# A change to a kernel

A Trainium2 kernel in raw Bass. Each change is traced through the code before it is run; then its result is given, and at the end why.

## The inputs

From the reference program:

~~~python
D_MODEL = 1024
BATCH = 1
SEQ = 128
DEPTH = 2
DEC_BATCH = 1
DEC_SEQ = 512
PAST_LEN = 128
GRID_W = 64
HEAD_DIM = 64
N_HEADS = D_MODEL // HEAD_DIM
H_RET = N_HEADS // 2
H_NA = N_HEADS - H_RET
RET_DK = HEAD_DIM
RET_DV = HEAD_DIM
RET_CHUNK = 128
WIN_R = 8
WIN_C = 16
NA_QB = 16
NA_KBW = NA_QB + WIN_C
NA_NCB = GRID_W // NA_QB
MLA_HEADS = N_HEADS
MLA_Q_LORA = 384
MLA_KV_LORA = 256
MLA_NOPE = 64
MLA_ROPE = 32
MLA_V = 64
MLA_SCALE = (MLA_NOPE + MLA_ROPE) ** -0.5
ROPE_BASE = 10000.0
D_FF = 4 * D_MODEL
Q_BLOCK = 128
N_A_LAYERS = (DEPTH + 1) // 2
N_C_LAYERS = DEPTH // 2
EPS = 1e-6
NEG_INF = -1e30
AC_IN = 2 * H_RET * RET_DK + 2 * H_RET * RET_DV + 3 * H_NA * HEAD_DIM
AC_OUT = H_RET * RET_DV + H_NA * HEAD_DIM
C_IN = MLA_Q_LORA + MLA_KV_LORA + MLA_ROPE
kernel_name = 'hybrid_retention_na_mla_flow_step'
~~~

The reference program's inputs, by name, type and shape:

~~~text
x_prompt: float32 [1, 128, 1024]
x_sample: float32 [1, 512, 1024]
state_ret_fwd: float32 [1, 1, 8, 64, 64]
state_ret_bwd: float32 [1, 1, 8, 64, 64]
cache_na_k: float32 [1, 1, 8, 128, 64]
cache_na_v: float32 [1, 1, 8, 128, 64]
cache_mla_ckv: float32 [1, 1, 128, 256]
cache_mla_kpe: float32 [1, 1, 128, 32]
c: float32 [1, 1024]
c_ctx: float32 [1024]
w_ada: float32 [2, 1024, 6144]
b_ada: float32 [2, 6144]
norm_gains: float32 [2, 4, 1024]
w_mlp_in: float32 [2, 1024, 4096]
w_mlp_out: float32 [2, 4096, 1024]
w_in_ac: float32 [1, 1024, 3584]
w_out_ac: float32 [1, 1024, 1024]
ret_decay_fwd: float32 [1, 8]
ret_decay_bwd: float32 [1, 8]
na_rpb: float32 [1, 8, 15, 31]
w_in_c: float32 [1, 1024, 672]
mla_q_norm: float32 [1, 384]
mla_kv_norm: float32 [1, 256]
w_uq: float32 [1, 384, 1536]
w_uk: float32 [1, 256, 1024]
w_uv: float32 [1, 256, 1024]
w_out_c: float32 [1, 1024, 1024]
~~~

## The kernel

This version passes the check below. Parts that the changes do not touch are left out, as marked.

~~~python
from contextlib import ExitStack
import concourse.bass as bass
from concourse import mybir
F32 = mybir.dt.float32
F32R = mybir.dt.float32r
ALU = mybir.AluOpType
ACT = mybir.ActivationFunctionType
AX = mybir.AxisListType
P = 128
D = 1024
KD = D // P
TL, TC = 512, 128
T = TL + TC
NP = 128
HALF = T // 2
ROWS, GRID_W = 8, 64
BLK = P // ROWS
NB = TL // P
# ... lines 19 to 22 left out
NKEY = KW * ROWS
RPB_R, RPB_C = 15, 31
KQ, KKV = 3, 2
ROPE = 32
DFF = 4096
CH = 8
NCH = DFF // (CH * P)
EPS = 1e-6
MLA_SCALE = 96 ** -0.5
LN2 = 0.6931471805599453
LOWEST = -3.0e38
STAGE = 4
PIECE = 1024
SHIFT1, SCALE1, GATE1, SHIFT2, SCALE2, GATE2 = range(6)
A1, G1, A2, G2 = range(4)
ROW_GAIN, ROW_C, ROW_CTX, ROW_QN, ROW_KVN, VROWS = 0, 64, 72, 80, 83, 85
NORMS = (("in0", KD), ("y0a", KD), ("in0m", KD), ("y0m", KD), ("in1", KD), ("cq", KQ), ("ckv", KKV),
         ("y1a", KD), ("in1m", KD), ("y1m", KD))
# ... lines 41 to 44 left out
def first_of(table):
    out, at = {}, 0
# ... lines 47 to 54 left out
    for _, n, who in UNITS:
# ... lines 56 to 59 left out
            out.append((a if "a" in w else 0, d if "d" in w else 0))
    return out
# ... lines 62 to 67 stand in the diff
MOD_NO = {"in0": 0, "in0m": 1, "in1": 2, "in1m": 3}
N_NA = NH * (NB + 1)
N_MLA = NH_MLA * (NB + 1)
ADA_W = 256
N_ADA = 2 * 6 * D // ADA_W
ADA_RING = 3
ADA_SPLIT = 13
FIRST_KEY = (0, 64, 192, 256)
SPAN = ((0, TL), (TL, T))
def build(nc, i, o):
    top = ExitStack()
    with top:
        def sem(name):
            return top.enter_context(nc.semaphore(name))
        def sb(name, shape, dt=F32, stack=top):
            return stack.enter_context(nc.sbuf_tensor(name, shape, dt))
# ... lines 84 to 90 left out
        ps = top.enter_context(nc.psum_tensor("ps", [P, 8, 512], F32))
# ... lines 92 to 94 left out
        def two(ap):
            return ap.rearrange("p (n c) -> p n c", n=2)
        xT = sb("xT", [P, KD, T])
        ident = sb("ident", [P, P])
        ones = sb("ones", [P, P])
        gnb = sb("gnb", [P, P])
        vecT = sb("vecT", [P, VROWS])
        badaT = sb("badaT", [P, 2, 48])
        mod = sb("mod", [P, 2, 48, 2])
        coef = sb("coef", [P, 2, 4, KD, 2])
# ... lines 105 to 110 stand in the diff
        w_hi = sb("w_hi", [P, 2, PIECE], F32R)
        w_lo = sb("w_lo", [P, 2, PIECE], F32R)
        xtok, vrow, brow = lay(0, ("xtok", [P, 5, D], F32), ("vrow", [VROWS, P], F32), ("brow", [96, P], F32))
# ... lines 114 to 124 left out
        bias, mask, bm, kpast, vpast, s32, pA, pTA, smA, nkt, nvs = lay(
# ... lines 126 to 129 left out
        hM_hi, hM_lo, h2_hi, h2_lo, yT, r32, s2 = lay(
            0, ("hM_hi", [P, KD, T], F32R), ("hM_lo", [P, KD, T], F32R), ("h2_hi", [P, CH, T], F32R),
            ("h2_lo", [P, CH, T], F32R), ("yT", [P, KD, T], F32), ("r32", [P, 2, T], F32), ("s2", [P, 2, T], F32))
        qm, km, vm, ck_hi, ck_lo, kmas, rope, ckn = lay(
# ... lines 134 to 143 left out
        decay_in, dist_in = sem("decay_in"), sem("dist_in")
        w_in = [sem(f"w_in{n}") for n in range(STAGE)]
        ret_in, na_in, na_bias_in, mla_in = sem("ret_in"), sem("na_in"), sem("na_bias_in"), sem("mla_in")
        stored = sem("stored")
        w_hi_done, w_lo_done = sem("w_hi_done"), sem("w_lo_done")
        unit_done, act_evac, dve_evac = sem("unit_done"), sem("act_evac"), sem("dve_evac")
# ... lines 150 to 156 stand in the diff
        d_arg, d_exp, e_exp, qe_done = [sem(n) for n in ("d_arg", "d_exp", "e_exp", "qe_done")]
        rs_done, sd_done, ret_done, ret_out = [sem(n) for n in ("rs_done", "sd_done", "ret_done", "ret_out")]
        kd_t, kd_done, fin_done, fin_out = [sem(n) for n in ("kd_t", "kd_done", "fin_done", "fin_out")]
        g_exp, g_done, gn_mm, gn_cen, gn_sq, gn_var, gn_root, gn_done = [
            sem(n) for n in ("g_exp", "g_done", "gn_mm", "gn_cen", "gn_sq", "gn_var", "gn_root", "gn_done")]
# ... lines 162 to 168 left out
        pc_t, pc_out, tok_t, tok_out, kmas_done, km_rope, qrope_done, vm_done, vm_out, km_zero, ctx_rope = [
            sem(n) for n in ("pc_t", "pc_out", "tok_t", "tok_out", "kmas_done", "km_rope", "qrope_done", "vm_done",
                             "vm_out", "km_zero", "ctx_rope")]
        m_s, m_max, m_e, m_p, m_t, m_pt, m_pv, m_out = [
            sem(n) for n in ("m_s", "m_max", "m_e", "m_p", "m_t", "m_pt", "m_pv", "m_out")]
        y_t, y_out = sem("y_t"), sem("y_out")
# ... lines 175 to 177 left out
            def link(self, instruction):
                self.n += 1
                instruction.then_inc(self.sem, 1)
                self.engine.wait_ge(self.sem, self.at + self.n)
# ... lines 182 to 194 left out
        def piece_source(name, j):
# ... lines 196 to 207 left out
            if name.startswith("mlp"):
                layer, c, j = int(name[3]), j // 16, j % 16
                if j < CH:
# ... lines 211 to 216 stand in the diff
                    if name == "in_c" and n - PIECE_AT[name] == 5:
                        return KD * 64
# ... lines 219 to 232 left out
        def act_split(act, n, at=0):
# ... lines 234 to 242 left out
        def dve_split(dve, n, at=0):
            if isinstance(at, int) and n + at >= PIECE_AT["end"]:
                return
            width = piece_width(n)
            dve.wait_ge(w_hi_done, n + 1 + at)
            nc.vector.tensor_tensor(w_lo[:, n % 2, 0:width], stage[:, n % STAGE, 0:width],
                                    w_hi[:, n % 2, 0:width].bitcast(F32), ALU.subtract).then_inc(w_lo_done, 1)
        def load_ada(queue, n):
            src = i["w_ada"][n // (N_ADA // 2)].rearrange("(k p) m -> p k m", p=P)
            c = ADA_W * (n % (N_ADA // 2))
# ... lines 253 to 260 stand in the diff
        def _(sp):
            def load_piece(name, j):
                n = PIECE_AT[name] + j
                src = piece_source(name, j)
                if n >= STAGE:
                    sp.wait_ge(w_lo_done, n - STAGE + 1)
                dst = stage[:, n % STAGE, 0:piece_width(n)].rearrange("p (k m) -> p k m", k=src.shape[1])
                sp.dma_start(dst, src).then_inc(w_in[n % STAGE], 16)
            def load_pieces(name):
                for j in range(dict(PIECES)[name]):
                    load_piece(name, j)
            def load_mlp(layer):
                first = PIECE_AT[f"mlp{layer}"]
                with sp.Fori(0, NCH) as c:
                    for j in range(2 * CH):
                        n = first + j
                        sp.wait_ge(w_lo_done, n - STAGE + 1 + c * (2 * CH))
                        if j < CH:
                            src = mlp_in[layer][:, :, bass.ds(c * (CH * P) + P * j, P)]
# ... lines 280 to 329 left out
            for c in range(BLK):
                for r in range(ROWS):
                    q = ROWS * c + r
                    sp.dma_start(bias[q:q + 1, :, :, c + 1:c + 1 + RPB_C],
                                 rpb[0:1, :, ROWS - 1 - r:2 * ROWS - 1 - r, :]).then_inc(na_bias_in, 16)
            sp.dma_start(o["new_na_v"][0, 0].rearrange("h t d -> t h d"),
                         nv[:, NB, :].rearrange("p (h d) -> p h d", h=NH)).then_inc(stored, 16)
            sp.wait_ge(nk_out, NH)
            sp.dma_start(o["new_na_k"][0, 0].rearrange("h t d -> t h d"), nkt[:]).then_inc(stored, 16)
            for j in range(STAGE, 8):
                load_piece("out0", j)
            load_mlp(0)
            load_pieces("in_c")
            sp.dma_start(pastc[:, 0:256], i["cache_mla_ckv"][0, 0]).then_inc(mla_in, 16)
            sp.dma_start(pastc[:, 256:288], i["cache_mla_kpe"][0, 0]).then_inc(mla_in, 16)
            sp.dma_start(rope[:], i["c_rope"]).then_inc(mla_in, 16)
            load_pieces("uq")
            load_pieces("uk")
            sp.wait_ge(tok_out, 1)
            sp.dma_start(o["new_mla_ckv"][0, 0], tokc[:, 0:256]).then_inc(stored, 16)
            sp.dma_start(o["new_mla_kpe"][0, 0], tokc[:, 256:288]).then_inc(stored, 16)
# ... lines 351 to 363 stand in the diff
            def free_pair(g, at=0):
                if g >= 2:
                    a, d = EVAC[g - 2]
                    if a:
                        pe.wait_ge(act_evac, a + at)
                    if d:
                        pe.wait_ge(dve_evac, d + at)
            def unit(g, n, k_tiles, m, x_hi, x_lo, at=0, half_at=0, ready=None, base=0, wide=None):
                wide = wide or m
                pe.wait_ge(w_lo_done, n + 1 + at)
                free_pair(g, half_at)
                hi, lo = [w[:, n % 2, 0:k_tiles * wide].rearrange("p (k m) -> p k m", k=k_tiles)[:, :, base:base + m]
                          for w in (w_hi, w_lo)]
                for k in range(k_tiles):
                    if ready:
                        ready(k)
                    for s in range(2):
                        out = ps[0:m, 2 * (g % 2) + s, 0:HALF]
                        xh, xl = [x[:, k, s * HALF:(s + 1) * HALF] for x in (x_hi, x_lo)]
                        mm(out, lo[:, k], xh, start=k == 0, stop=False)
# ... lines 384 to 413 stand in the diff
                pe.wait_ge(ada_in[n % ADA_RING], 16 * (n // ADA_RING + 1))
                if n >= 2:
                    pe.wait_ge(modrow_done, n - 1)
                ring = ada_a if n < ADA_SPLIT else ada_b
                for k in range(KD):
                    last = mm(ps[0:2, n % 2, 0:ADA_W], csil[:, k, :], ring[:, n % ADA_RING, k, :],
                              start=k == 0, stop=k == KD - 1)
                last.then_inc(ada_done, 1)
                if n not in (0, 8, ADA_SPLIT):
                    turn_mod(n - 1)
                if n in (7, ADA_SPLIT - 1, N_ADA - 1):
                    turn_mod(n)
            pe.wait_ge(c_ready, 1)
            for n in range(3):
                ada_step(n)
            pe.wait_ge(x_in, 16 * (ROWS + 1))
# ... lines 430 to 445 stand in the diff
                unit(j, j, KD, P, hA_hi, hA_lo, ready=h_ready("in0") if j == 0 else None)
            V_BANKS = (4, 5, 6, 7, 0)
# ... lines 448 to 585 left out
            def project_out(layer):
                name = f"out{layer}"
                for j in range(8):
                    unit(UNIT_AT[name] + j, PIECE_AT[name] + j, KD, P, h2_hi, h2_lo,
                         ready=(lambda k: pe.wait_ge(o_lo_done, KD * layer + k + 1)) if j == 0 else None)
            def mlp(layer):
                g0, n0 = UNIT_AT[f"mlp{layer}"], PIECE_AT[f"mlp{layer}"]
                with pe.Fori(0, NCH) as c:
                    for j in range(2 * CH):
                        if j < CH:
                            ready = h_ready("in0m" if layer == 0 else "in1m") if j == 0 else None
                            unit(g0 + j, n0 + j, KD, P, hM_hi, hM_lo, at=c * (2 * CH), half_at=c * CH, ready=ready)
                        else:
                            ready = (lambda k: pe.wait_ge(h2_lo_done, layer * NCH * CH + k + 1 + c * CH)) \
                                if j == CH else None
                            unit(g0 + j, n0 + j, CH, P, h2_hi, h2_lo, at=c * (2 * CH), half_at=c * CH, ready=ready)
            pe.wait_ge(na_max, N_NA)
# ... lines 603 to 622 stand in the diff
                unit(g0 + h, n0 + h // 2, KQ, P, cq_hi, cq_lo, ready=ready, base=P * (h % 2), wide=2 * P)
            pe.wait_ge(cn_lo, KQ + KKV)
            pe.wait_ge(pc_out, 1)
            for k in range(KKV):
                nc.tensor.transpose(ps[:, 6, P * k:P * (k + 1)], ckn[:, k, TL + NP:T + NP], ident[:])
            nc.tensor.transpose(ps[:, 7, 0:ROPE], cT[0:ROPE, 5, TL:T], ident[0:ROPE, 0:ROPE]).then_inc(tok_t, 1)
            pe.wait_ge(tok_out, 1)
            g0, n0 = UNIT_AT["uk"], PIECE_AT["uk"]
# ... lines 631 to 691 left out
            for t in range(N_MLA + 3):
# ... lines 693 to 695 left out
                    mla_turn(t - 2)
                if t >= 3:
# ... lines 698 to 765 stand in the diff
                kind, m, src = j // 4, j % 4, pair(j)
                if kind == 0:
# ... lines 768 to 773 left out
                elif kind == 3:
                    last = f(two(oT[:, 4 + m, :]), src, ACT.Copy, scale=HD ** -0.5)
                else:
# ... lines 777 to 782 stand in the diff
            act.wait_ge(v_out, 10)
            def ret_copy(h):
# ... lines 785 to 787 left out
                f(oT[rows, h // 2, TL:T], ps[0:64, 7, 0:P], ACT.Copy).then_inc(ret_out, 1)
# ... lines 789 to 800 left out
            for h in range(NH):
                act.wait_ge(fin_done, h + 1)
                f(fin[:, h, :], ps[:, 2 + h % 2, 0:HD], ACT.Copy).then_inc(fin_out, 1)
            act.wait_ge(kd_done, NH)
# ... lines 805 to 812 stand in the diff
                mod_rows(n)
                if n + ADA_RING < N_ADA:
# ... lines 815 to 851 left out
            def mlp(layer):
                g0, n0 = UNIT_AT[f"mlp{layer}"], PIECE_AT[f"mlp{layer}"]
                base = layer * NCH * CH
                def chunk(c):
                    at, half = c * (2 * CH), c * CH
                    for j in range(2 * CH):
                        act_split(act, n0 + j + 1, at)
                        if j < CH:
                            act.wait_ge(unit_done, g0 + j + 1 + at)
                            if not isinstance(c, int) or base + j - 1 + half > 0:
                                act.wait_ge(h2_lo_done, base + j - 1 + half)
# ... lines 863 to 883 stand in the diff
                act_split(act, n + 1)
# ... lines 885 to 901 stand in the diff
                f(ck_hi[:, k, :], ckn[:, k, :], ACT.Copy).then_inc(cn_hi, 1)
            f(kmas[96:P, TL + NP:T + NP], cT[0:ROPE, 5, TL:T], ACT.Copy).then_inc(km_rope, 1)
# ... lines 904 to 941 left out
            def mla_copy(t):
# ... lines 943 to 946 left out
                src = ps[:, 4:6, :].rearrange("p n c -> p (n c)")
# ... lines 948 to 956 left out
            for k in range(KD):
                for s in range(2):
                    rows = slice(64 * s, 64 * s + 64)
                    last = f(h2_hi[rows, k, :], qm[rows, 2 * k + s, :], ACT.Copy)
# ... lines 961 to 1004 stand in the diff
                    last.then_inc(h_full, 1)
                    if beside:
                        beside(k)
# ... lines 1008 to 1014 stand in the diff
                last.then_inc(mod_out, 1)
                which = {SCALE1: A1, GATE1: G1, SCALE2: A2, GATE2: G2}.get(c // 4)
                if c % 4 == 3 and which is not None:
                    dve.wait_ge(mod_out, n + 1)
                    part = c // 4
                    for g in range(2):
                        gain = vecT[:, ROW_GAIN + 32 * layer + 8 * which:ROW_GAIN + 32 * layer + 8 * which + 8]
                        m = mod[:, layer, 8 * part:8 * part + 8, g]
                        last = stt(coef[:, layer, which, :, g], m, 1.0 if which in (A1, A2) else 0.0, gain,
# ... lines 1024 to 1038 stand in the diff
            ts(w, w, 1e-30, None, ALU.max).then_inc(decay_arg, 1)
            ts(big, y, 0.5, None, ALU.is_gt)
            link(ts(y, y, 0.5, None, ALU.min))
# ... lines 1042 to 1054 left out
            link(tt(out, ln, s, ALU.add))
            for s_ in range(2):
                last = ts(kdec[:, s_, :], out[:, 8 * s_:8 * s_ + 8], kpos[:, s_:s_ + 1], None, ALU.mult)
# ... lines 1058 to 1080 stand in the diff
                if part:
                    for n in range(25, 29):
                        dve_split(dve, n)
# ... lines 1084 to 1117 left out
            for h in range(NH):
# ... lines 1119 to 1122 left out
                for s_ in range(2):
                    last = ts(kd[:, h % 2, HD * s_:HD * (s_ + 1)], ps[:, h % 2, c:c + HD], kdec[:, s_, h:h + 1], None,
# ... lines 1125 to 1138 stand in the diff
                m = s // 2
                if s % 2 == 0:
# ... lines 1141 to 1224 left out
            add_residual("y0a", 0, G1)
            modulate("in0m", 0, A2, SHIFT2)
# ... lines 1227 to 1246 stand in the diff
            dve.wait_ge(act_evac, EVAC[UNIT_AT["in_c"] + 5][0])
            tt(rt[0:ROPE, 0, :], cT[0:ROPE, 5, 0:TL], rope[0:ROPE, :], ALU.mult)
            link(tt(rt[0:ROPE, 1, :], cT[ROPE:64, 5, 0:TL], rope[ROPE:64, :], ALU.mult))
            tt(kmas[64:96, 0:TL], rt[0:ROPE, 0, :], rt[0:ROPE, 1, :], ALU.add).then_inc(km_rope, 1)
# ... lines 1251 to 1303 left out
            add_residual("y1m", 1, G2)
        @block.gpsimd
# ... lines 1306 to 1321 stand in the diff
                    sub(lo[:, k, :], nt[:, k % 2, :], hi[:, k, :].bitcast(F32), ALU.subtract).then_inc(h_lo_done, 1)
            low_parts("in0", hA_hi, hA_lo)
            pool.wait_ge(stored, 32)
# ... lines 1325 to 1330 left out
            for n in range(8 * 4):
# ... lines 1332 to 1335 left out
                sub(bm[:, n % 2, 0:NKEY].rearrange("p (c r) -> p c r", r=ROWS),
                    bias[:, h, :, u:u + KW].rearrange("p r c -> p c r"),
                    mask[:, b, :].rearrange("p (c r) -> p c r", r=ROWS), ALU.add).then_inc(bm_done, 1)
            def output_low(layer, src):
                for k in range(KD):
# ... lines 1341 to 1354 stand in the diff
            for k in range(KKV):
                pool.wait_ge(cn_hi, KQ + k + 1)
                sub(ck_lo[:, k, :], ckn[:, k, :], ck_hi[:, k, :].bitcast(F32), ALU.subtract).then_inc(cn_lo, 1)
            pool.wait_ge(cn_lo, KQ + KKV)
            nc.gpsimd.memset(qm[64:96, :, TL:T], 0.0).then_inc(ctx_rope, 1)
# ... lines 1360 to 1369 left out
            def heads_low(k):
                for s in range(2):
# ... lines 1372 to 1374 left out
                    elif k:
                        pool.wait_ge(o_lo_done, KD + k)
# ... lines 1377 to 1385 stand in the diff
        "w_out_c"]
_OUTS = [("y_prompt", (1, 128, 1024)), ("y_sample", (1, 512, 1024)), ("new_ret_fwd", (1, 1, 8, 64, 64)),
# ... lines 1388 to 1440 left out
~~~

## The check

Each version is built for the chip and then run in the instruction-level simulator with its race detector on. The run must end, and the outputs must be finite and agree with the reference within bounds. A version can fail by a data race, a semaphore race, a deadlock, NaN or inf, wrong values, a read of memory that it has not written, or a refusal by the build. The simulator fills memory that was never written with NaN and refuses most reads of bytes that still belong to an earlier tile. The race detector takes semaphore waits and drains, with what follows from them, as order. Queue order serves between TensorE's matmuls and transposes, except in the row-tile case below; on another engine it does not order a compute instruction's write after an earlier compute instruction's read, whatever the distance. It also counts as data races, when nothing orders them, two engines on one PSUM bank and 32-partition quadrant, reads included; two matmuls from different row tiles of one tiling mode into one bank and quadrant; and two Pool instructions in which different Q7 cores both read or both write the same 16 partitions, the cores being counted from each operand's start partition. A wait on an engine's compute instruction covers its earlier compute instructions. Most reads of SBUF or PSUM bytes last written under another tensor's name are refused, padding included.

## Change 1, to the kernel above

~~~diff
--- before.py
+++ after.py
@@ -62,6 +62,7 @@
 NORM_AT = first_of(NORMS)
 NORM_NO = {name: n for n, (name, _) in enumerate(NORMS)}
 NORM_K = dict(NORMS)
+ADD_AT = {name: sum(k - 2 for _, k in NORMS[:n]) for n, (name, _) in enumerate(NORMS)}
 PIECE_AT = first_of(PIECES)
 UNIT_AT = first_of(UNITS)
 EVAC = evacuations()
@@ -105,6 +106,8 @@
         csil, cexp = sb("csil", [P, KD, 2]), sb("cexp", [P, 16])
         dec, lg, kpos, kdec = sb("dec", [P, 16]), sb("lg", [P, 8, 16]), sb("kpos", [P, 2]), sb("kdec", [P, 2, NH])
         rstd = sb("rstd", [P, T])
+        rs = sb("rs", [P, 2, 5])
+        eps = sb("eps", [P, 1])
         sq = sb("sq", [P, 2, T])
         nt = sb("nt", [P, 2, T])
         stage = sb("stage", [P, STAGE, PIECE])
@@ -150,7 +153,8 @@
         filled, rows_t, rows_out, x_t, x_out = [sem(n) for n in ("filled", "rows_t", "rows_out", "x_t", "x_out")]
         c_exp, c_ready = sem("c_exp"), sem("c_ready")
         ada_done, modrow_done, mod_t, mod_out = [sem(n) for n in ("ada_done", "modrow_done", "mod_t", "mod_out")]
-        sq_done, sq_used, ms_out, root_done = [sem(n) for n in ("sq_done", "sq_used", "ms_out", "root_done")]
+        sq_done, added, sums_done, root_done, rs_ready, rstd_done = [
+            sem(n) for n in ("sq_done", "added", "sums_done", "root_done", "rs_ready", "rstd_done")]
         x_done, h_full, h_hi_done, h_lo_done = [sem(n) for n in ("x_done", "h_full", "h_hi_done", "h_lo_done")]
         v_done, v_out = sem("v_done"), sem("v_out")
         decay_exp, decay_arg = sem("decay_exp"), sem("decay_arg")
@@ -211,6 +215,12 @@
                     return mlp_in[layer][:, :, P * (CH * c + j):P * (CH * c + j + 1)]
                 return mlp_out[layer][:, CH * c:CH * (c + 1), P * (j - CH):P * (j - CH + 1)]
             return mats[name][:, :, P * j:P * (j + 1)]
+        def sums_at(name):
+            c = 256 + 8 * (name == "ckv")
+            return ps[:, 5, c:c + 5]
+        def spread(name):
+            b = 6 if name == "ckv" else 4
+            return ps[:, b:b + 2, :].rearrange("p n c -> p (n c)")[:, 0:T]
         def piece_width(n):
             for name, k in PIECES:
                 if PIECE_AT[name] <= n < PIECE_AT[name] + k:
@@ -253,8 +263,11 @@
             ring = ada_a if n < ADA_SPLIT else ada_b
             queue.dma_start(ring[:, n % ADA_RING], src[:, :, c:c + ADA_W]).then_inc(ada_in[n % ADA_RING], 16)
         def gn_step(n):
-            s, odd = divmod(n - ADA_SPLIT - 4, 2)
-            return s if 0 <= s < 8 and not odd else None
+            m, at = divmod(n - ADA_SPLIT - 8, 5)
+            return 2 * m + at // 2 if 0 <= m < 4 and at in (0, 2) else None
+        def gate_step(n):
+            m = (n - ADA_SPLIT) // 2
+            return m if m < 4 and (n - ADA_SPLIT) % 2 == 0 else None
         block = top.enter_context(nc.Block())
         grid = lambda x: x.rearrange("(r c) d -> c r d", c=GRID_W)
         @block.sync
@@ -351,13 +364,14 @@
             load_pieces("uv")
             load_pieces("out1")
             load_mlp(1)
-            for b in range(5):
-                sp.wait_ge(y_out, 2 * b + 2)
-            for r in range(ROWS):
-                sp.dma_start(o["y_sample"][0, r * GRID_W:(r + 1) * GRID_W, :].rearrange("(b c) d -> c b d", b=NB),
-                             ytok[r:P:ROWS, 0:NB, :]).then_inc(stored, 16)
-            sp.dma_start(o["y_prompt"][0], ytok[:, NB, :]).then_inc(stored, 16)
-            sp.wait_ge(stored, 16 * 15)
+            for g in range(2):
+                sp.wait_ge(y_out, 4 * g + 4)
+                cols = slice(512 * g, 512 * (g + 1))
+                for r in range(ROWS):
+                    dst = o["y_sample"][0, r * GRID_W:(r + 1) * GRID_W, cols].rearrange("(b c) d -> c b d", b=NB)
+                    sp.dma_start(dst, ytok[r:P:ROWS, 0:NB, cols]).then_inc(stored, 16)
+                sp.dma_start(o["y_prompt"][0, :, cols], ytok[:, NB, cols]).then_inc(stored, 16)
+            sp.wait_ge(stored, 16 * 24)
         @block.tensor
         def _(pe):
             mm = nc.tensor.matmul
@@ -384,30 +398,43 @@
                         mm(out, hi[:, k], xl, start=False, stop=False)
                         last = mm(out, hi[:, k], xh, start=False, stop=k == k_tiles - 1)
                 last.then_inc(unit_done, 1)
-            def mean_square(name):
-                at, no = NORM_AT[name], NORM_NO[name]
-                if no:
-                    pe.wait_ge(ms_out, no)
-                for k in range(NORM_K[name]):
-                    pe.wait_ge(sq_done, at + k + 1)
-                    for s in range(2):
-                        last = mm(ps[:, 4 + s, 0:HALF], ones[:], sq[:, (at + k) % 2, s * HALF:(s + 1) * HALF],
-                                  start=k == 0, stop=k == NORM_K[name] - 1)
-                    last.then_inc(sq_used, 1)
+            def sum_squares(name):
+                at, no, n = NORM_AT[name], NORM_NO[name], NORM_K[name]
+                pe.wait_ge(sq_done, at + 1)
+                if n > 2:
+                    pe.wait_ge(added, ADD_AT[name] + n - 2)
+                for b in range(5):
+                    mm(sums_at(name)[:, b:b + 1], rstd[:, P * b:P * (b + 1)], ones[:, 0:1],
+                       start=b == 0, stop=False)
+                pe.wait_ge(sq_done, at + n)
+                for b in range(5):
+                    last = mm(sums_at(name)[:, b:b + 1], sq[:, (n - 1) % 2, P * b:P * (b + 1)], ones[:, 0:1],
+                              start=False, stop=b == 4)
+                last.then_inc(sums_done, 1)
+            def spread_root(name):
+                no = NORM_NO[name]
+                pe.wait_ge(rs_ready, no + 1)
+                for b in range(5):
+                    last = mm(spread(name)[:, P * b:P * (b + 1)], rs[:, no % 2, b:b + 1].to_broadcast([P, P]),
+                              ident[:], start=True, stop=True)
+                last.then_inc(rstd_done, 1)
+            def norm(name):
+                sum_squares(name)
+                spread_root(name)
             def h_ready(name):
                 return lambda k: pe.wait_ge(h_lo_done, KD * MOD_NO[name] + k + 1)
             pe.wait_ge(const_in, 16)
-            pe.wait_ge(filled, 4)
+            pe.wait_ge(filled, 5)
             pe.wait_ge(rows_in, 16 * 6)
-            nc.tensor.transpose(ps[:, 3, 0:VROWS], vrow[:], ident[0:VROWS, 0:VROWS]).then_inc(rows_t, 1)
-            nc.tensor.transpose(ps[:, 4, 0:96], brow[:], ident[0:96, 0:96]).then_inc(rows_t, 1)
+            nc.tensor.transpose(ps[:, 4, 0:VROWS], vrow[:], ident[0:VROWS, 0:VROWS]).then_inc(rows_t, 1)
+            nc.tensor.transpose(ps[:, 5, 0:96], brow[:], ident[0:96, 0:96]).then_inc(rows_t, 1)
             def turn_mod(n):
                 pe.wait_ge(modrow_done, n + 1)
-                if n:
-                    pe.wait_ge(mod_out, n)
+                if n >= 2:
+                    pe.wait_ge(mod_out, n - 1)
                 modrow = modrow_a if n < ADA_SPLIT else modrow_b
                 for j in range(2):
-                    last = nc.tensor.transpose(ps[:, 2, 2 * j:2 * j + 2],
+                    last = nc.tensor.transpose(ps[:, 2 + n % 2, 2 * j:2 * j + 2],
                                                modrow[:, n % 2, P * j:P * (j + 1)], ident[0:2, 0:2])
                 last.then_inc(mod_t, 1)
             def ada_step(n):
@@ -430,16 +457,21 @@
             pe.wait_ge(rows_out, 2)
             for j in range(10):
                 b, g = j // 2, j % 2
-                if j >= 5:
-                    pe.wait_ge(x_out, j - 4)
+                if j >= 4:
+                    pe.wait_ge(x_out, j - 3)
                 for n in range(4):
-                    last = nc.tensor.transpose(ps[:, 3 + j % 5, P * n:P * (n + 1)],
+                    last = nc.tensor.transpose(ps[:, 4 + j % 4, P * n:P * (n + 1)],
                                                xtok[:, b, P * (4 * g + n):P * (4 * g + n + 1)], ident[:])
                 last.then_inc(x_t, 1)
             ada_step(3)
             ada_step(4)
-            mean_square("in0")
-            for n in range(5, ADA_SPLIT):
+            pe.wait_ge(x_out, 10)
+            for n in range(5, 7):
+                ada_step(n)
+            sum_squares("in0")
+            ada_step(7)
+            spread_root("in0")
+            for n in range(8, ADA_SPLIT):
                 ada_step(n)
             pe.wait_ge(mod_out, ADA_SPLIT)
             for j in range(20):
@@ -603,20 +635,25 @@
             pe.wait_ge(na_pt, N_NA)
             pe.wait_ge(na_out, N_NA)
             project_out(0)
-            mean_square("y0a")
-            mean_square("in0m")
+            norm("y0a")
+            norm("in0m")
             mlp(0)
-            mean_square("y0m")
-            mean_square("in1")
+            norm("y0m")
+            norm("in1")
             g0, n0 = UNIT_AT["in_c"], PIECE_AT["in_c"]
-            for j in range(6):
-                unit(g0 + j, n0 + j, KD, P if j < 5 else 64, hM_hi, hM_lo, ready=h_ready("in1") if j == 0 else None)
             pe.wait_ge(mla_in, 16 * 3)
             for k in range(KKV):
                 nc.tensor.transpose(ps[:, 6, P * k:P * (k + 1)], pastc[:, P * k:P * (k + 1)], ident[:])
             nc.tensor.transpose(ps[0:ROPE, 7, 0:P], pastc[:, 256:288], ident[:]).then_inc(pc_t, 1)
-            mean_square("cq")
-            mean_square("ckv")
+            for j in range(6):
+                unit(g0 + j, n0 + j, KD, P if j < 5 else 64, hM_hi, hM_lo, ready=h_ready("in1") if j == 0 else None)
+                if j == 3:
+                    sum_squares("cq")
+                if j == 4:
+                    spread_root("cq")
+            sum_squares("ckv")
+            pe.wait_ge(pc_out, 1)
+            spread_root("ckv")
             g0, n0 = UNIT_AT["uq"], PIECE_AT["uq"]
             for h in range(NH_MLA):
                 ready = (lambda k: pe.wait_ge(cn_lo, k + 1)) if h == 0 else None
@@ -698,68 +735,74 @@
                     mla_values(t - 3)
             pe.wait_ge(m_e, N_MLA)
             project_out(1)
-            mean_square("y1a")
-            mean_square("in1m")
+            norm("y1a")
+            norm("in1m")
             mlp(1)
-            mean_square("y1m")
+            norm("y1m")
             pe.wait_ge(dve_evac, EVAC[-1][1])
-            pe.wait_ge(ms_out, len(NORMS))
-            pe.wait_ge(x_done, 4 * KD)
-            for j in range(10):
-                b, g = j // 2, j % 2
-                if j >= 8:
-                    pe.wait_ge(y_out, j - 7)
-                for n in range(4):
-                    last = nc.tensor.transpose(ps[:, j % 8, P * n:P * (n + 1)],
-                                               xT[:, 4 * g + n, P * b:P * (b + 1)], ident[:])
+            for k in range(KD):
+                pe.wait_ge(x_done, 3 * KD + k + 1)
+                if k >= 2:
+                    pe.wait_ge(y_out, k - 1)
+                for b in range(5):
+                    last = nc.tensor.transpose(ps[:, 2 * (k % 2) + b // 4, P * (b % 4):P * (b % 4 + 1)],
+                                               xT[:, k, P * b:P * (b + 1)], ident[:])
                 last.then_inc(y_t, 1)
         @block.scalar
         def _(act):
             chain = Chain(act, "act_chain")
             f = nc.scalar.activation
-            def squares(name, src, ready):
-                at, no = NORM_AT[name], NORM_NO[name]
-                for k in range(NORM_K[name]):
+            def square(name, k, src):
+                no = NORM_NO[name]
+                if k == 0 and no:
+                    act.wait_ge(sums_done, no)
+                if k >= 3:
+                    act.wait_ge(added, ADD_AT[name] + k - 2)
+                dst = sq[:, k % 2, :] if k else rstd[:]
+                f(dst, src, ACT.Square).then_inc(sq_done, 1)
+            def square_root(name, features):
+                no = NORM_NO[name]
+                act.wait_ge(sums_done, no + 1)
+                if no >= 2:
+                    act.wait_ge(rstd_done, no - 1)
+                f(rs[:, no % 2, :], sums_at(name), ACT.Sqrt, scale=1.0 / features, bias=eps[:]).then_inc(root_done, 1)
+            def x_norm(name, ready):
+                for k in range(KD):
                     ready(k)
-                    if at + k >= 2:
-                        act.wait_ge(sq_used, at + k - 1)
-                    f(sq[:, (at + k) % 2, :], src(k), ACT.Square).then_inc(sq_done, 1)
-                act.wait_ge(ms_out, no + 1)
-                f(rstd[:], rstd[:], ACT.Sqrt).then_inc(root_done, 1)
+                    square(name, k, xT[:, k, :])
+                square_root(name, D)
             def operand(name, out, beside=None):
                 for k in range(KD):
                     act.wait_ge(h_full, KD * MOD_NO[name] + k + 1)
                     f(out[:, k, :], nt[:, k % 2, :], ACT.Copy).then_inc(h_hi_done, 1)
                     if beside:
                         beside(k)
+            def y_square(name, k, g0):
+                if k >= 0:
+                    act.wait_ge(dve_evac, EVAC[g0 + k][1])
+                    square(name, k, yT[:, k, :])
             def mod_rows(n):
                 act.wait_ge(ada_done, n + 1)
                 if n >= 2:
                     act.wait_ge(mod_t, n - 1)
                 modrow = modrow_a if n < ADA_SPLIT else modrow_b
                 f(modrow[:, n % 2, :], ps[0:2, n % 2, 0:ADA_W], ACT.Copy).then_inc(modrow_done, 1)
-            def residual_norms(yname, src, xcount, ready):
-                squares(yname, lambda k: src[:, k, :], ready)
-                if xcount is not None:
-                    squares(xcount[0], lambda k: xT[:, k, :], lambda k: act.wait_ge(x_done, xcount[1] + k + 1))
             act.wait_ge(rows_out, 1)
             f(cexp[:], vecT[:, ROW_C:ROW_C + 16], ACT.Exp, scale=-1.0).then_inc(c_exp, 1)
-            act.wait_ge(decay_in, 16 * 3)
-            f(lg[:, 0, :], dec[:], ACT.Exp, scale=LN2).then_inc(decay_exp, 1)
-            act.wait_ge(decay_arg, 1)
-            f(lg[:, 2, :], lg[:, 1, :], ACT.Ln).then_inc(decay_exp, 1)
-            act.wait_ge(decay_arg, 2)
-            f(kdec[:], kdec[:], ACT.Exp).then_inc(decay_exp, 1)
             for n in range(5):
                 mod_rows(n)
-            squares("in0", lambda k: xT[:, k, :], lambda k: act.wait_ge(x_out, 10))
-            for n in range(5, 8):
-                mod_rows(n)
+            act.wait_ge(x_out, 10)
+            for k in range(KD):
+                square("in0", k, xT[:, k, :])
+                if k in (3, 6):
+                    mod_rows(5 + k // 6)
+            square_root("in0", D)
+            mod_rows(7)
             operand("in0", hA_hi, lambda k: mod_rows(7 + k // 2) if k in (2, 4, 6) else None)
             for n in range(11, ADA_SPLIT):
                 mod_rows(n)
             act_split(act, 0)
-            act.wait_ge(filled, 6)
+            act.wait_ge(filled, 7)
             for j in range(20):
                 act_split(act, j + 1)
                 act.wait_ge(unit_done, j + 1)
@@ -777,6 +820,13 @@
                     f(two(kzn[0:64, 2 * m, 0:T]), pair(j, slice(0, 64)), ACT.Copy)
                     last = f(two(kzn[64:P, 2 * m + 1, 0:T]), pair(j, slice(64, P)), ACT.Copy)
                 last.then_inc(act_evac, 1)
+                if j == 8:
+                    act.wait_ge(decay_in, 16 * 3)
+                    f(lg[:, 0, :], dec[:], ACT.Exp, scale=LN2).then_inc(decay_exp, 1)
+                    act.wait_ge(decay_arg, 1)
+                    f(lg[:, 2, :], lg[:, 1, :], ACT.Ln).then_inc(decay_exp, 1)
+                    act.wait_ge(decay_arg, 2)
+                    f(kdec[:], kdec[:], ACT.Exp).then_inc(decay_exp, 1)
             for n in range(21, 29):
                 act_split(act, n)
             act.wait_ge(ret_in, 16 * 3)
@@ -805,8 +855,8 @@
             for n in range(ADA_SPLIT, ADA_SPLIT + ADA_RING):
                 load_ada(nc.scalar, n)
             for n in range(ADA_SPLIT, N_ADA):
-                m = n - ADA_SPLIT
-                if m < 4:
+                m = gate_step(n)
+                if m is not None:
                     if m >= 2:
                         act.wait_ge(g_done, m - 1)
                     f(nt[:, m % 2, :], gate[:, m, :], ACT.Exp, scale=-1.0).then_inc(g_exp, 1)
@@ -863,21 +913,27 @@
                             f(two(r32[:, j % 2, :]), pair(g0 + j), ACT.Relu).then_inc(act_evac, 1)
                             act.wait_ge(act_evac, EVAC[g0][0] + j + half)
                             f(h2_hi[:, j, :], r32[:, j % 2, :], ACT.Square).then_inc(h2_hi_done, 1)
+                        elif isinstance(c, int) and c == NCH - 1:
+                            y_square(f"y{layer}m", j - CH - 1, last0)
+                last0 = g0 + NCH * 2 * CH - CH
                 chunk(0)
                 with act.Fori(1, NCH - 1) as c:
                     chunk(c)
                 chunk(NCH - 1)
+                y_square(f"y{layer}m", KD - 1, last0)
             act.wait_ge(na_out, N_NA)
             for k in range(KD):
                 f(h2_hi[:, k, :], oT[:, k, :], ACT.Copy).then_inc(o_hi_done, 1)
             for j in range(8):
                 act_split(act, PIECE_AT["out0"] + j + 1)
-            e0 = EVAC[UNIT_AT["out0"]][1]
-            residual_norms("y0a", yT, ("in0m", 0), lambda k: act.wait_ge(dve_evac, e0 + k))
+                y_square("y0a", j - 1, UNIT_AT["out0"])
+            y_square("y0a", KD - 1, UNIT_AT["out0"])
+            square_root("y0a", D)
+            x_norm("in0m", lambda k: act.wait_ge(x_done, k + 1))
             operand("in0m", hM_hi)
             mlp(0)
-            e1 = EVAC[UNIT_AT["in_c"] - 1][1]
-            residual_norms("y0m", yT, ("in1", KD), lambda k: act.wait_ge(dve_evac, e1))
+            square_root("y0m", D)
+            x_norm("in1", lambda k: act.wait_ge(x_done, KD + k + 1))
             operand("in1", hM_hi)
             for j in range(6):
                 g, n = UNIT_AT["in_c"] + j, PIECE_AT["in_c"] + j
@@ -885,17 +941,20 @@
                 act.wait_ge(unit_done, g + 1)
                 m = P if j < 5 else 64
                 f(two(cT[0:m, j, :]), pair(g, slice(0, m)), ACT.Copy).then_inc(act_evac, 1)
-            e2 = EVAC[UNIT_AT["in_c"]][0]
+                if j < 5:
+                    act.wait_ge(act_evac, EVAC[g][0])
+                    square("cq" if j < KQ else "ckv", j % KQ, cT[:, j, :])
+                if j == KQ:
+                    square_root("cq", KQ * P)
             act.wait_ge(pc_t, 1)
             for k in range(KKV):
                 f(ckn[:, k, TL:TL + NP], ps[:, 6, P * k:P * (k + 1)], ACT.Copy)
             act.wait_ge(km_zero, 1)
             f(kmas[96:P, TL:TL + NP], ps[0:ROPE, 7, 0:P], ACT.Copy).then_inc(pc_out, 1)
-            squares("cq", lambda k: cT[:, k, :], lambda k: act.wait_ge(act_evac, e2 + k))
+            square_root("ckv", KKV * P)
             for k in range(KQ):
                 act.wait_ge(cn_full, k + 1)
                 f(cq_hi[:, k, :], nt[:, k % 2, :], ACT.Copy).then_inc(cn_hi, 1)
-            squares("ckv", lambda k: cT[:, KQ + k, :], lambda k: act.wait_ge(act_evac, e2 + KQ + k))
             act.wait_ge(pc_out, 1)
             for k in range(KKV):
                 act.wait_ge(cn_full, KQ + k + 1)
@@ -961,44 +1020,49 @@
                 last.then_inc(o_hi_done, 1)
             for j in range(8):
                 act_split(act, PIECE_AT["out1"] + j + 1)
-            e3 = EVAC[UNIT_AT["out1"]][1]
-            residual_norms("y1a", yT, ("in1m", 2 * KD), lambda k: act.wait_ge(dve_evac, e3 + k))
+                y_square("y1a", j - 1, UNIT_AT["out1"])
+            y_square("y1a", KD - 1, UNIT_AT["out1"])
+            square_root("y1a", D)
+            x_norm("in1m", lambda k: act.wait_ge(x_done, 2 * KD + k + 1))
             operand("in1m", hM_hi)
             mlp(1)
-            residual_norms("y1m", yT, None, lambda k: act.wait_ge(dve_evac, EVAC[-1][1]))
-            for j in range(10):
-                b, g = j // 2, j % 2
-                act.wait_ge(y_t, j + 1)
-                f(ytok[:, b, 512 * g:512 * (g + 1)], ps[:, j % 8, :], ACT.Copy).then_inc(y_out, 1)
+            square_root("y1m", D)
+            for k in range(KD):
+                act.wait_ge(y_t, k + 1)
+                src = ps[:, 2 * (k % 2):2 * (k % 2) + 2, :].rearrange("p n c -> p (n c)")[:, 0:T]
+                f(ytok[:, :, P * k:P * (k + 1)], src.rearrange("p (b f) -> p b f", b=5), ACT.Copy).then_inc(y_out, 1)
         @block.vector
         def _(dve):
             chain = Chain(dve, "dve_chain")
             link = chain.link
             tt, ts, stt = nc.vector.tensor_tensor, nc.vector.tensor_scalar, nc.vector.scalar_tensor_tensor
-            def root(name, features):
-                at, no = NORM_AT[name], NORM_NO[name]
-                dve.wait_ge(sq_used, at + NORM_K[name])
-                ts(two(rstd[:]), ps[:, 4:6, 0:HALF], 1.0 / features, EPS, ALU.mult, ALU.add).then_inc(ms_out, 1)
+            def root(name):
+                no = NORM_NO[name]
                 dve.wait_ge(root_done, no + 1)
-                link(nc.vector.reciprocal(rstd[:], rstd[:]))
+                nc.vector.reciprocal(rs[:, no % 2, :], rs[:, no % 2, :]).then_inc(rs_ready, 1)
+            def spread_ready(name):
+                dve.wait_ge(rstd_done, NORM_NO[name] + 1)
+                return spread(name)
             def add_residual(name, layer, which):
-                root(name, D)
+                root(name)
+                rstd = spread_ready(name)
                 first = KD * (2 * layer + (which == G2))
                 for k in range(KD):
                     if k >= 2:
                         dve.wait_ge(x_done, first + k - 1)
-                    link(tt(nt[:, k % 2, :], yT[:, k, :], rstd[:], ALU.mult))
+                    link(tt(nt[:, k % 2, :], yT[:, k, :], rstd, ALU.mult))
                     for g, (a, b) in enumerate(SPAN):
                         last = stt(xT[:, k, a:b], nt[:, k % 2, a:b], coef[:, layer, which, k, g:g + 1],
                                    xT[:, k, a:b], ALU.mult, ALU.add)
                     last.then_inc(x_done, 1)
             def modulate(name, layer, which, shift, beside=None):
                 if not beside:
-                    root(name, D)
+                    root(name)
+                rstd = spread_ready(name)
                 for k in range(KD):
                     if k >= 2:
                         dve.wait_ge(h_lo_done, KD * MOD_NO[name] + k - 1)
-                    link(tt(nt[:, k % 2, :], xT[:, k, :], rstd[:], ALU.mult))
+                    link(tt(nt[:, k % 2, :], xT[:, k, :], rstd, ALU.mult))
                     for g, (a, b) in enumerate(SPAN):
                         last = ts(nt[:, k % 2, a:b], nt[:, k % 2, a:b], coef[:, layer, which, k, g:g + 1],
                                   mod[:, layer, 8 * shift + k, g:g + 1], ALU.mult, ALU.add)
@@ -1008,7 +1072,7 @@
             def mod_columns(n):
                 layer, c = divmod(n, N_ADA // 2)
                 dve.wait_ge(mod_t, n + 1)
-                cols = ps[:, 2, 0:4].rearrange("p (j g) -> p j g", g=2)
+                cols = ps[:, 2 + n % 2, 0:4].rearrange("p (j g) -> p j g", g=2)
                 for g in range(2):
                     last = tt(mod[:, layer, 2 * c:2 * c + 2, g], cols[:, :, g], badaT[:, layer, 2 * c:2 * c + 2],
                               ALU.add)
@@ -1024,15 +1088,34 @@
                                    ALU.add, ALU.mult)
                     link(last)
             dve.wait_ge(rows_t, 1)
-            nc.vector.tensor_copy(vecT[:], ps[:, 3, 0:VROWS]).then_inc(rows_out, 1)
+            nc.vector.tensor_copy(vecT[:], ps[:, 4, 0:VROWS]).then_inc(rows_out, 1)
             dve.wait_ge(rows_t, 2)
-            nc.vector.tensor_copy(badaT[:].rearrange("p l f -> p (l f)"), ps[:, 4, 0:96]).then_inc(rows_out, 1)
+            nc.vector.tensor_copy(badaT[:].rearrange("p l f -> p (l f)"), ps[:, 5, 0:96]).then_inc(rows_out, 1)
             dve.wait_ge(c_exp, 1)
             link(ts(cexp[:], cexp[:], 1.0, None, ALU.add))
             link(nc.vector.reciprocal(cexp[:], cexp[:]))
             for g in range(2):
                 last = tt(csil[:, :, g], vecT[:, ROW_C + 8 * g:ROW_C + 8 * g + 8], cexp[:, 8 * g:8 * g + 8], ALU.mult)
             last.then_inc(c_ready, 1)
+            mod_columns(0)
+            mod_columns(1)
+            for j in range(10):
+                b, g = j // 2, j % 2
+                dve.wait_ge(x_t, j + 1)
+                nc.vector.tensor_copy(xT[:, 4 * g:4 * g + 4, P * b:P * (b + 1)],
+                                      ps[:, 4 + j % 4, :].rearrange("p (k t) -> p k t", k=4)).then_inc(x_out, 1)
+            mod_columns(2)
+            mod_columns(3)
+            for n in range(4, 6):
+                mod_columns(n)
+            root("in0")
+            for n in range(6, 8):
+                mod_columns(n)
+            modulate("in0", 0, A1, SHIFT1, lambda k: mod_columns(7 + k // 2) if k in (2, 4, 6) else None)
+            for n in range(11, ADA_SPLIT):
+                mod_columns(n)
+            for n in range(10):
+                dve_split(dve, n)
             dve.wait_ge(decay_exp, 1)
             y, w, ln, z, z2, s, big, out = [lg[:, n, :] for n in range(8)]
             link(ts(w, y, -1.0, 1.0, ALU.mult, ALU.add))
@@ -1058,23 +1141,7 @@
             last.then_inc(decay_arg, 1)
             back = lg[:, 0, 0:8]
             link(ts(back, out[:, 8:16], -1.0, None, ALU.mult))
-            mod_columns(0)
-            mod_columns(1)
-            for j in range(10):
-                b, g = j // 2, j % 2
-                dve.wait_ge(x_t, j + 1)
-                nc.vector.tensor_copy(xT[:, 4 * g:4 * g + 4, P * b:P * (b + 1)],
-                                      ps[:, 3 + j % 5, :].rearrange("p (k t) -> p k t", k=4)).then_inc(x_out, 1)
-            mod_columns(2)
-            mod_columns(3)
-            root("in0", D)
-            for n in range(4, 8):
-                mod_columns(n)
-            modulate("in0", 0, A1, SHIFT1, lambda k: mod_columns(7 + k // 2) if k in (2, 4, 6) else None)
-            for n in range(11, ADA_SPLIT):
-                mod_columns(n)
-            dve_split(dve, 0)
-            for n in range(1, 24):
+            for n in range(10, 24):
                 dve_split(dve, n)
             dve_split(dve, 24)
             for part in range(2):
@@ -1125,14 +1192,14 @@
                               ALU.mult)
                 last.then_inc(kd_done, 1)
             for n in range(ADA_SPLIT, N_ADA):
-                m = n - ADA_SPLIT
-                if m < 4:
+                if n > ADA_SPLIT:
+                    mod_columns(n - 1)
+                m = gate_step(n)
+                if m is not None:
                     dve.wait_ge(g_exp, m + 1)
                     link(ts(nt[:, m % 2, :], nt[:, m % 2, :], 1.0, None, ALU.add))
                     link(nc.vector.reciprocal(nt[:, m % 2, :], nt[:, m % 2, :]))
                     tt(gate[:, m, :], gate[:, m, :], nt[:, m % 2, :], ALU.mult).then_inc(g_done, 1)
-                if n > ADA_SPLIT:
-                    mod_columns(n - 1)
                 s = gn_step(n)
                 if s is None:
                     continue
@@ -1227,20 +1294,23 @@
             mlp(0)
             add_residual("y0m", 0, G2)
             modulate("in1", 1, A1, SHIFT1)
-            for j in range(6):
+            for j in range(5):
                 dve_split(dve, PIECE_AT["in_c"] + j + 1)
-            root("cq", KQ * P)
+            root("cq")
+            dve_split(dve, PIECE_AT["uq"])
+            rstd_q = spread_ready("cq")
             for k in range(KQ):
                 if k >= 2:
                     dve.wait_ge(cn_lo, k - 1)
-                link(tt(nt[:, k % 2, :], cT[:, k, :], rstd[:], ALU.mult))
+                link(tt(nt[:, k % 2, :], cT[:, k, :], rstd_q, ALU.mult))
                 ts(nt[:, k % 2, :], nt[:, k % 2, :], vecT[:, ROW_QN + k:ROW_QN + k + 1], None, ALU.mult)\
                     .then_inc(cn_full, 1)
-            root("ckv", KKV * P)
+            root("ckv")
+            rstd_kv = spread_ready("ckv")
             dve.wait_ge(cn_lo, KQ)
             dve.wait_ge(pc_out, 1)
             for k in range(KKV):
-                link(tt(nt[:, k, :], cT[:, KQ + k, :], rstd[:], ALU.mult))
+                link(tt(nt[:, k, :], cT[:, KQ + k, :], rstd_kv, ALU.mult))
                 gain = vecT[:, ROW_KVN + k:ROW_KVN + k + 1]
                 ts(ckn[:, k, 0:TL], nt[:, k, 0:TL], gain, None, ALU.mult)
                 ts(ckn[:, k, TL + NP:T + NP], nt[:, k, TL:T], gain, None, ALU.mult).then_inc(cn_full, 1)
@@ -1306,16 +1376,22 @@
         def _(pool):
             sub = nc.gpsimd.tensor_tensor
             nc.gpsimd.memset(ones[:], 1.0).then_inc(filled, 1)
+            nc.gpsimd.memset(eps[:], EPS).then_inc(filled, 1)
             nc.gpsimd.memset(gnb[:], 0.0).then_inc(filled, 1)
-            pool.wait_ge(filled, 2)
+            pool.wait_ge(filled, 3)
             nc.gpsimd.memset(gnb[0:64, 0:64], 1.0 / HD).then_inc(filled, 1)
             nc.gpsimd.memset(gnb[64:P, 64:P], 1.0 / HD).then_inc(filled, 1)
-            pool.wait_ge(filled, 4)
-            pool.wait_ge(x_out, 10)
-            pool.wait_ge(rows_out, 2)
+            pool.wait_ge(filled, 5)
             nc.gpsimd.memset(kz[:], 0.0).then_inc(filled, 1)
-            pool.wait_ge(filled, 5)
+            pool.wait_ge(rows_t, 2)
             nc.gpsimd.memset(kzn[:], 0.0).then_inc(filled, 1)
+            def add_squares(name):
+                for k in range(1, NORM_K[name] - 1):
+                    pool.wait_ge(sq_done, NORM_AT[name] + k + 1)
+                    if k > 1:
+                        pool.wait_ge(added, ADD_AT[name] + k - 1)
+                    sub(rstd[:], rstd[:], sq[:, k % 2, :], ALU.add).then_inc(added, 1)
+            add_squares("in0")
             def low_parts(name, hi, lo):
                 for k in range(KD):
                     pool.wait_ge(h_hi_done, KD * MOD_NO[name] + k + 1)
@@ -1341,14 +1417,18 @@
                     pool.wait_ge(o_hi_done, KD * layer + k + 1)
                     src(k).then_inc(o_lo_done, 1)
             output_low(0, lambda k: sub(h2_lo[:, k, :], oT[:, k, :], h2_hi[:, k, :].bitcast(F32), ALU.subtract))
-            pool.wait_ge(ms_out, NORM_NO["y0a"] + 1)
+            add_squares("y0a")
+            add_squares("in0m")
             pool.wait_ge(x_done, KD)
             nc.gpsimd.memset(yT[:], 0.0).then_inc(y_zero, 1)
             low_parts("in0m", hM_hi, hM_lo)
+            add_squares("y0m")
+            add_squares("in1")
             low_parts("in1", hM_hi, hM_lo)
             pool.wait_ge(h_lo_done, 3 * KD)
             nc.gpsimd.memset(kmas[64:P, :], 0.0).then_inc(km_zero, 1)
             pool.wait_ge(km_zero, 1)
+            add_squares("cq")
             for k in range(KQ):
                 pool.wait_ge(cn_hi, k + 1)
                 sub(cq_lo[:, k, :], nt[:, k % 2, :], cq_hi[:, k, :].bitcast(F32), ALU.subtract).then_inc(cn_lo, 1)
@@ -1377,9 +1457,12 @@
                     last = sub(h2_lo[rows, k, :], qm[rows, 2 * k + s, :], h2_hi[rows, k, :].bitcast(F32), ALU.subtract)
                 return last
             output_low(1, heads_low)
+            add_squares("y1a")
+            add_squares("in1m")
             pool.wait_ge(x_done, 3 * KD)
             nc.gpsimd.memset(yT[:], 0.0).then_inc(y_zero, 1)
             low_parts("in1m", hM_hi, hM_lo)
+            add_squares("y1m")
 _INS = ["x_prompt", "x_sample", "state_ret_fwd", "state_ret_bwd", "cache_na_k", "cache_na_v", "cache_mla_ckv",
         "cache_mla_kpe", "c", "c_ctx", "w_ada", "b_ada", "norm_gains", "w_mlp_in", "w_mlp_out", "w_in_ac",
         "w_out_ac", "ret_decay_fwd", "ret_decay_bwd", "na_rpb", "mla_q_norm", "mla_kv_norm", "w_uk", "w_uv",
~~~

### Trace

1. The hunks, in order.
- `ADD_AT`: base count of `added`, k−2 per norm.
- New tensors `rs` [P,2,5] and `eps` [P,1].
- Semaphores `added`, `sums_done`, `rs_ready`, `rstd_done` replace `sq_used`, `ms_out`.
- `sums_at`: bank 5, columns 256:261 (264:269 for ckv). `spread`: banks 4–5 (6–7 for ckv), 640 columns.
- `gn_step` moves later; `gate_step` is new.
- SP: stores in two column halves, `y_out` 4 and 8, `stored` 24×16.
- PE: `sum_squares`, `spread_root`; row transposes to banks 4, 5; `turn_mod` on banks 2+n%2; x transposes on banks 4–7; in0, cq, ckv reordered; final transposes per k on banks 0–3.
- ACT: `square` (k=0 into `rstd`), `square_root` (reads bank 5), `y_square`; decay block moved to j==8; gate steps; final copies.
- DVE: `root` on `rs`; `add_residual` and `modulate` read `spread` from PSUM; x copies ahead of the decay block; cq and ckv.
- Pool: `eps` memset, changed waits around `kz` and `kzn`, `add_squares`.

2. Counts. `filled`: ones, eps, gnb, two gnb blocks make 5, kz 6, kzn 7; PE waits 5 and ACT waits 7, as counted. `stored`: the old 15 was 6 plus 9 stores; now 6 + 2×9 = 24. `add_squares` runs k=1..n−2, n−2 increments, matching `ADD_AT` (in0 0, y0a 6, in0m 12). ckv has n=2, adds nothing, and Pool never calls it.

3. Values. `sum_squares` gives out[m,0] = Σp rstd[p,128b+m], then adds the last square from `sq[(n-1)%2]`. `start=b == 0` clears the bits of bank 5 once; b=1..4 overwrite disjoint columns and the second round accumulates. The Trainium skill, PSUM — Partial Sum Buffer, names this idiom as working. `spread_root` gives out[m,c] = rs[c,b], the reciprocal root of token 128b+c on every partition. DVE's `tt` takes one PSUM input, which is legal. Whether a zero-step `to_broadcast` stationary operand builds, the Trainium skill does not say; it stays a small open risk.

4. `rstd`, `sq`, `eps`. Square k=0 waits `sums_done` ≥ no, so PE has read `rstd` and the last `sq`, and PE had waited for all adds. Square k=3 reuses slot 1 and waits `added` ≥ ADD_AT+1, the add of k=1; k=7 waits +5, the add of k=5. Pool's first add waits `sq_done` ≥ at+2, covering squares 0 and 1. `eps` is read after `sums_done`, and PE waited `filled` 5 earlier. These are ordered.

5. Start-up, deadlock? PE `ada_step(6)` runs `turn_mod(5)`, needing `modrow_done` 6, given by `mod_rows(5)` after square 3. `mod_rows(6)` needs `ada_done` 7 and `mod_t` 5, both issued before `sum_squares`. `ada_step(7)` runs `turn_mod(7)`, needing `modrow_done` 8 (after `square_root`, which needs only `sums_done` 1) and `mod_out` 6 (`mod_columns(5)`, ahead of `root`). `spread_root` needs `rs_ready` 1, from `root("in0")`, which stands before `mod_columns(6)`. No cycle forms.

6. Start-up banks. Banks 4 and 5 take x transposes after `rows_out` 2. j≥4 waits `x_out` j−3, the copy of j−4 from the same bank. `pe.wait_ge(x_out, 10)` precedes the in0 sums in bank 5. `turn_mod(n)` waits `mod_out` n−1, the reader of n−2 on the same bank. `spread_root` writes bank 5 after `rs_ready`, which follows `root_done`, so ACT's read there is over.

7. Decay block. ACT at j=8 has issued `act_split(9)`, so `dve_split(9)` gets `w_hi_done` 10 and DVE reaches `decay_exp` 1; the exchange completes before split 10 on both engines.

8. `kz`, `kzn`. The waits `x_out` 10 and `rows_out` 2 go; `kz` now follows only `filled` 5, `kzn` follows `rows_t` 2. The layout of both is left out, so overlap with `xtok` cannot be decided. Bank 3 in the second ada phase, beside `fin` and the gn banks, is likewise decided by lines left out.

9. Bank 5 holds two things. `spread` for b=4 is flat columns 512:640, that is bank 5 columns 0:128, all 128 partitions. `sums_at` is bank 5 columns 256:261, all 128 partitions. Are the next norm's sums written while DVE still reads the former spread? Take y0a then in0m.
- DVE `add_residual("y0a")`, trip k: `tt(nt[:, k % 2, :], yT[:, k, :], rstd, ALU.mult)` reads banks 4 and 5; the last `stt` raises `x_done` to k+1.
- PE `sum_squares("in0m")`: at=16, waits `sq_done` 17 and `added` 12+6=18, then the first five `mm(sums_at(name)...)` write bank 5.
- `added` 18 comes from Pool's add k=6, which waits `sq_done` 16+7=23.
- `sq_done` 23 is square k=6, which waits `x_done` 7.
- `x_done` 7 is DVE trip k=6. Trip k=7 comes after it.

10. Is trip 7's read ordered the other way? It waits `x_done` 6 and, earlier, `rstd_done` 2, which PE raised before `sum_squares("in0m")`. Nothing there comes from the new matmuls. PE's `pe.wait_ge(sq_done, at + n)`, 24, does imply `x_done` 8, but it stands after the first five matmuls. So a TensorE write and a DVE read of bank 5, same quadrants, have no wait between them in either direction. The columns differ, yet the Trainium skill, PSUM — Partial Sum Buffer, states that a different address in one bank and quadrant still collides, and the check counts it as a data race. The order is missing on every schedule.

11. The same pattern recurs: y0m then in1, y1a then in1m. For ckv, `sum_squares("ckv")` waits only `sq_done` and writes bank 5 columns 264:269, while DVE reads `rstd_q` in banks 4–5 after `rstd_done` 6; neither waits on the other. ACT's `square_root("ckv")` also reads bank 5 before it waits on `cn_full`.

12. Remaining places. y0a's sums wait `added` 12 and `sq_done` 16, fed by `dve_evac`, with the splits issued one piece ahead; no cycle. cq: square ckv 0 at j=3 waits `sums_done` 6, raised right after unit 3. `spread_root("ckv")` on banks 6–7 waits `pc_out` 1. `gn_step` yields 0..7 over n=21..38, below 48, after the gates at 13, 15, 17, 19. Final transposes wait `y_out` k−1 for the bank pair of k−2; `ytok`'s layout is left out.

13. Weighing. The bank 5 conflict of steps 9–10 follows from printed lines and is certain, first met at in0m in layer 0. The open points of step 8 come earlier but are undecided, and would mostly show as a race too. A refusal of the broadcast operand is possible but unsupported. The forecast is a data race on PSUM bank 5 between PE's first `sum_squares("in0m")` matmuls and DVE's k=7 read of the y0a spread.

Verdict before the run: it fails with a data race (chance of passing: 6 in 100).

### Result

The version failed with a data race.

~~~text
PsumBankConflict: PSUM bank conflict (core 0): PE WRITE(ps) and the earlier DVE READ(ps) both use PSUM bank 5, partitions 0-31, and nothing orders them: the earlier instruction is DVE instruction #648 and engine PE is only synchronized with DVE instructions through #647.
Prior Instruction I-11889 : DVE TensorTensor wait:S[x_done]>=6 out=[dt.float32@nt_set+640:[[1280, 128], [1, 640]]] in=[dt.float32@yT_set+4480:[[5120, 128], [1, 640]], dt.float32@ps_set+2048:[[4096, 128], [1, 640]]] op=AluOpType.mult  update:S[dve_chain]++1
Current Instruction I-3816 :  PE Matmult wait:S[added]>=18 out=[dt.float32@ps_set+2816:[[4096, 128], [1, 1]]] in=[dt.float32@ones_set:[[128, 128], [1, 1]], dt.float32@rstd_set:[[640, 128], [1, 128]]] start_tensor_calc=True stop_tensor_calc=False tile_size=(128, 128) tile_position=(0, 0) 
~~~

## Trying a fix

Steps 9 and 10 found this: the matmul released by `added` 18 writes bank 5, and DVE read #648, waiting `x_done` 6, is trip k=7. Waiting for the norm's last square supplies that order. Step 11's ckv sums need another bank: waiting on `cn_full` 3 would deadlock.

~~~diff
--- before.py
+++ after.py
@@ -217,6 +217,5 @@
             return mats[name][:, :, P * j:P * (j + 1)]
         def sums_at(name):
-            c = 256 + 8 * (name == "ckv")
-            return ps[:, 5, c:c + 5]
+            return ps[:, 7 if name == "ckv" else 5, 256:261]
         def spread(name):
             b = 6 if name == "ckv" else 4
@@ -401,5 +400,5 @@
             def sum_squares(name):
                 at, no, n = NORM_AT[name], NORM_NO[name], NORM_K[name]
-                pe.wait_ge(sq_done, at + 1)
+                pe.wait_ge(sq_done, at + n)
                 if n > 2:
                     pe.wait_ge(added, ADD_AT[name] + n - 2)
@@ -407,5 +406,4 @@
                     mm(sums_at(name)[:, b:b + 1], rstd[:, P * b:P * (b + 1)], ones[:, 0:1],
                        start=b == 0, stop=False)
-                pe.wait_ge(sq_done, at + n)
                 for b in range(5):
                     last = mm(sums_at(name)[:, b:b + 1], sq[:, (n - 1) % 2, P * b:P * (b + 1)], ones[:, 0:1],
@@ -652,6 +650,6 @@
                 if j == 4:
                     spread_root("cq")
+            pe.wait_ge(pc_out, 1)
             sum_squares("ckv")
-            pe.wait_ge(pc_out, 1)
             spread_root("ckv")
             g0, n0 = UNIT_AT["uq"], PIECE_AT["uq"]
~~~

The eighth square waits on the residual's eighth `x_done`, so every spread read precedes the sums of in0m, in1 and in1m. For ckv, `pc_out` closes ACT's reads of bank 7 before the sums, and ACT raises it before `square_root("ckv")`, so no cycle forms; the spread follows `rs_ready`. Later attention stages rest on left-out lines and may hide another conflict, but the printed orders hold, so passing is likelier than not. Chance of passing: 80 in 100.

The patched version passed the check.

The pass confirms that the bank 5 conflict is gone; the patched version was not run on a chip. The patch cures the fault. It gives up the start of the sums before a norm's last square, and adds that order even for in0, cq, ckv and the y norms, where no residual's read needed it. The ckv hunks were not run alone. That ckv sums "need another bank" holds for ACT's printed order.

## Why change 1 failed

The message gives the rule, and the Trainium skill, PSUM — Partial Sum Buffer, agrees: two engines collide on one bank and quadrant even at different columns. Before the change these multiplies read `rstd` from SBUF, and PE waited on `ms_out` for DVE's one PSUM read.

By that page, an overlap on a chip raises status 1004 and corrupts reads; whether these two overlap in time on a chip was not tested.

The trace in hindsight. Steps 9 and 10 decided it, and they hold.

Step 11's further conflicts (in1, in1m, ckv) were not run in the failing version, since the check stopped earlier; the patched version orders the first two by the later wait and moves the ckv sums to bank 7. Step 3 left the `to_broadcast` operand open: the build accepted it. Step 8 (`kz`, `kzn`, bank 3) and step 12's `ytok` remark rested on left-out lines; the patched version keeps that code, so the simulator finds no fault there, which settles nothing about the chip.

To carry over. When a change leaves a value in PSUM for a whole loop to read, work out every bank its flattened view reaches, then follow the waits of every other engine's next access to the same quadrants of those banks, a read included, back to the reader's last trip. Disjoint columns in one bank and quadrant give no protection.
